# A change to a kernel

A Trainium2 kernel in Tile. Each change is traced through the code before it is run; then its result is given, and at the end why.

## The inputs

From the reference program:

~~~python
D_MODEL = 1024
BATCH = 1
SEQ = 512
DEPTH = 1
PLE_DIM = 256
D_FF = 2816
N_HEADS = 8
N_KV_HEADS = 2
HEAD_DIM = 64
HEADS_PER_GROUP = N_HEADS // N_KV_HEADS
NSA_WIDTH = N_HEADS * HEAD_DIM
KV_WIDTH = N_KV_HEADS * HEAD_DIM
S5_WIDTH = D_MODEL - NSA_WIDTH
S5_GROUP = 16
S5_GROUPS = S5_WIDTH // S5_GROUP
S5_STATE = 64
CMP_LEN = 32
CMP_STRIDE = 16
CMP_HIDDEN = 256
SEL_BLOCK = 64
SEL_TOPK = 16
WINDOW = 512
Q_BLOCK = 128
ROPE_THETA = 10000.0
RMS_EPS = 1e-6
NEG = -1e30
BIG = 1e9
IN_COLS = NSA_WIDTH + 6 * KV_WIDTH + 3 * N_HEADS + S5_WIDTH
kernel_name = "hybrid_nsa_s5_macaron_block"
~~~

The reference program's inputs, by name, type and shape:

~~~text
x: float32 [1, 512, 1024]
p: float32 [1, 1, 512, 256]
norm_ffn1: float32 [1, 1024]
ffn1_w1: float32 [1, 1024, 2816]
ffn1_w3: float32 [1, 1024, 2816]
ffn1_w2: float32 [1, 2816, 1024]
norm_mix: float32 [1, 1024]
w_in: float32 [1, 1024, 1816]
cmp_pe_k: float32 [1, 32, 64]
cmp_pe_v: float32 [1, 32, 64]
cmp_wk1: float32 [1, 2048, 256]
cmp_wk2: float32 [1, 256, 64]
cmp_wv1: float32 [1, 2048, 256]
cmp_wv2: float32 [1, 256, 64]
s5_a_re: float32 [1, 32, 64]
s5_a_im: float32 [1, 32, 64]
s5_log_dt: float32 [1, 32]
s5_b_re: float32 [1, 32, 64, 16]
s5_b_im: float32 [1, 32, 64, 16]
s5_c_re: float32 [1, 32, 16, 64]
s5_c_im: float32 [1, 32, 16, 64]
s5_d: float32 [1, 32, 16]
s5_w_glu: float32 [1, 512, 512]
s5_b_glu: float32 [1, 512]
w_out: float32 [1, 1024, 1024]
norm_ffn2: float32 [1, 1024]
ffn2_w1: float32 [1, 1024, 2816]
ffn2_w3: float32 [1, 1024, 2816]
ffn2_w2: float32 [1, 2816, 1024]
norm_ple: float32 [1, 1024]
w_ple_gate: float32 [1, 1024, 1024]
w_ple: float32 [1, 256, 1024]
norm_final: float32 [1024]
~~~

## The kernel

This version passes the check below. Parts that the changes do not touch are left out, as marked.

~~~python
import math
from contextlib import ExitStack, nullcontext
import numpy as np
import concourse.bass as bass
import concourse.tile as tile
from concourse import mybir
from concourse._compat import with_exitstack
F32 = mybir.dt.float32
FR = mybir.dt.float32r
BF = mybir.dt.bfloat16
I32 = mybir.dt.int32
AF = mybir.ActivationFunctionType
OP = mybir.AluOpType
AX = mybir.AxisListType
D_MODEL = 1024
SEQ = 512
PLE_DIM = 256
D_FF = 2816
KT = D_MODEL // 128
FT_N = D_FF // 128
CHUNKS = [range(0, 6), range(6, 12), range(12, 17), range(17, 22)]
UNIT = 1024
NEG = -1e30
MAGIC = 12582912.0
LOG2E = 1.4426950408889634
NG = 32
GC = 4
NCH = NG // GC
def _ffn_order():
    order = []
    for c, fl in enumerate(CHUNKS):
        order.append(("up", fl[0]))
        if c:
            order.append(("down", c - 1))
        order.extend(("up", f) for f in fl[1:])
    order.append(("down", len(CHUNKS) - 1))
    return order
FFN_ORDER = _ffn_order()
def _unit_widths():
    w = []
    def ffn():
        for kind, i in FFN_ORDER:
            w.extend([UNIT, UNIT] if kind == "up" else [UNIT] * len(CHUNKS[i]))
# ... lines 44 to 53 left out
UNIT_W = _unit_widths()
UNIT_OFF = np.concatenate([[0], np.cumsum(UNIT_W)]).tolist()
@with_exitstack
def block_kernel(ctx: ExitStack, tc: tile.TileContext, a: dict, out: bass.AP):
    nc = tc.nc
    V, S, G, PE = nc.vector, nc.scalar, nc.gpsimd, nc.tensor
    PS = bass.MemoryType.PSUM
    pers = ctx.enter_context(tc.tile_pool(name="pers", bufs=1, side="right"))
    ring = ctx.enter_context(tc.tile_pool(name="ring", bufs=1, side="right"))
    psum = ctx.enter_context(tc.tile_pool(name="psum", bufs=2, space=PS))
    dram = ctx.enter_context(tc.tile_pool(name="dram", bufs=1, space=bass.MemoryType.DRAM))
    def pad(pool, n):
        if n:
            pool.tile([128, n // 4], F32, name="pad", bufs=1)
    def bank(tag, shape=(128, 512), dt=F32):
        return psum.tile(list(shape), dt, tag=tag, name="ps_" + tag)
    h = pers.tile([128, KT, SEQ], F32, name="h")
    pad(pers, PADS[0])
    xv = a["xT"].rearrange("(k p) t -> p k t", p=128)
    gains = pers.tile([128, 4, KT], F32, name="gains")
    raws, loads = {}, {}
    def load_unit(i, q, parts=None):
        w = UNIT_W[i]
        raw = ring.tile([128, UNIT], F32, tag="raw", name="raw", bufs=4)
        src = a["wpack"][128 * UNIT_OFF[i]:128 * UNIT_OFF[i + 1]]
        raws[i] = raw
        if parts is None:
            loads[i] = q.dma_start(raw[:, :w], src.rearrange("(p c) -> p c", c=w))
            return None
        src = src.rearrange("(n p c) -> n p c", p=128, n=len(parts))
        return [lambda c=c, i=i: q.dma_start(raw[:, c], src[i]) for i, c in enumerate(parts)]
    PARTS = [slice(i * 256, i * 256 + 256) for i in range(UNIT // 256)]
    w0, w1 = (load_unit(i, nc.sync, PARTS) for i in range(2))
# ... lines 87 to 95 left out
    ident = pers.tile([128, 128], F32, name="ident")
    nc.sync.dma_start(ident, a["ident"])
    identb = pers.tile([128, 128], BF, name="identb")
    G.tensor_copy(identb, ident)
    ones = pers.tile([128, 128], F32, name="ones")
    G.memset(ones, 1.0)
    pinned = tc.keep_in_program_order
    def mm(o, lhsT, rhs, start, stop, **kw):
        return PE.matmul(o, lhsT, rhs, start=start, stop=stop, **kw)
    unit_i = [0]
    wz = ring.tile([128, UNIT], FR, tag="hi", name="wz", bufs=3)[:, :SEQ // 2].bitcast(BF)
    V.memset(wz, 0.0)
    cold = bank("D")
    for i in range(COLD):
        pinned(mm(cold, wz[:, :128], wz, True, True))
    def unit(raw_only=False, keep=None, q=nc.scalar, after=None, at=None):
        i = unit_i[0] if at is None else at
        if at is None:
            unit_i[0] += 1
        w = UNIT_W[i]
        if i not in raws:
            load_unit(i, q)
        raw = raws.pop(i)
        if raw_only:
            return raw
        return split(raw, (slice(0, w),), keep, after)
    def free(i):
        return i
    def split_parts(raw, parts, keep=None, after=None, kept=free):
        pool, n = (keep, 5) if keep else (ring, 3)
        hi = pool.tile([128, UNIT], FR, tag="hi", name="hi", bufs=n)
        lo = pool.tile([128, UNIT], FR, tag="lo", name="lo", bufs=n)
        for c in parts:
            p, q = S.copy(hi[:, c], raw[:, c]), None
            with tc.issue_after(after.ins) if after else nullcontext():
                q = V.tensor_tensor(lo[:, c], raw[:, c], hi[:, c].bitcast(F32), OP.subtract)
            kept(p), kept(q)
            yield hi, lo
    def split(raw, parts=(slice(0, UNIT),), keep=None, after=None, kept=free):
        return list(split_parts(raw, parts, keep, after, kept))[-1]
    def mm3(o, wh, wl, xh, xl, first, last, kept=free):
        kept(mm(o, wh, xh, first, False))
        kept(mm(o, wh, xl, False, False))
        kept(mm(o, wl, xh, False, last))
    xpool = ctx.enter_context(tc.tile_pool(name="xpool", bufs=1))
    npool = ctx.enter_context(tc.tile_pool(name="npool", bufs=1, side="right"))
    class Norm:
        def __init__(self, gi, pool):
            self.gi = gi
            self.xh = pool.tile([128, KT, SEQ], FR, tag="xh", name="xh")
            self.xl = pool.tile([128, KT, SEQ], FR, tag="xl", name="xl")
            self.acc = npool.tile([128, SEQ], F32, tag="acc", name="acc", bufs=1)
        def split_k(self, k):
            g = gains[:, self.gi, k:k + 1]
            p = self.scaled = S.activation(self.xh[:, k, :], h[:, k, :], AF.Copy, scale=g)
            self.last = V.scalar_tensor_tensor(self.xl[:, k, :], h[:, k, :], g, self.xh[:, k, :].bitcast(F32),
                                               OP.mult, OP.subtract)
            return p, self.last
        def square(self, k, adder, tmp=None):
            if k == 0:
                return S.activation(self.acc, h[:, k, :], AF.Square)
            else:
                sq = tmp(k) if tmp else npool.tile([128, SEQ], F32, tag="sq", name="sq", bufs=1)
                S.activation(sq, h[:, k, :], AF.Square)
                adder.tensor_tensor(self.acc, self.acc, sq, OP.add)
        def feed(self, k):
            self.split_k(k)
            self.square(k, V)
        def quarter(self, r, c):
            return [[x[:, 4 * r + k, 256 * c:256 * c + 256] for x in (self.xh, self.xl)] for k in range(4)]
        def finish(self, pin=False):
            self.ri, pb = rsqrt_rows([self.acc], 4, pin)
            self.rb = npool.tile([128, SEQ], F32, tag="rb", name="rb", bufs=1)
            self.copied = V.tensor_copy(self.rb, pb)
    class Scaled(Norm):
        def __init__(self, gi, pool):
            self.gi = gi
            self.acc = npool.tile([128, SEQ], F32, tag="acc", name="acc", bufs=1)
        def feed(self, k):
            self.square(k, V)
        def spread(self, tmp, xpool, pool, pb):
            self.rb = pb
            self.xh, self.xl = (xpool.tile([128, KT, SEQ], FR, tag=n, name=n) for n in ("xh", "xl"))
            xs = [tmp() for _ in range(KT // 2)]
            def row(k):
                return xs[k // 2][:, k % 2]
            def scale(k):
                pinned(V.scalar_tensor_tensor(row(k), h[:, k, :], gains[:, self.gi, k:k + 1], pb, OP.mult, OP.mult))
                S.copy(self.xh[:, k], row(k))
            for k in range(KT + 1):
                if k < KT:
                    scale(k)
                if k:
                    self.last = pinned(V.tensor_tensor(self.xl[:, k - 1], row(k - 1),
                                                       self.xh[:, k - 1].bitcast(F32), OP.subtract))
            def quarter(r, c, i):
                return xs[2 * r + i][:, :, 256 * c:256 * c + 256]
            def combine(n, a, b, op):
                t = tmp().rearrange("p a (b c) -> p (a b) c", c=256)
                with tc.issue_after(self.last.ins):
                    for i in range(2):
                        V.tensor_tensor(t[:, 2 * i:2 * i + 2], a(i), b(i), op)
                hi = pool.tile([128, 4, 256], FR, name=f"sh{n}")
                lo = pool.tile([128, 4, 256], FR, name=f"sl{n}")
                S.copy(hi, t)
                V.tensor_tensor(lo, t, hi.bitcast(F32), OP.subtract)
                return [(hi[:, k], lo[:, k]) for k in range(4)], lambda i: t[:, 2 * i:2 * i + 2]
# ... lines 203 to 207 left out
            self.t = s1, s2, s3, s4
    def rsqrt_rows(parts, nb, pin=False, beside=None):
        steps = rsqrt_steps(parts, nb, pin, beside=beside)
        next(steps)
        return next(steps)
    def rsqrt_steps(parts, nb, pin=False, pin_last=False, beside=None):
        st = bank("D", (128, 4))[:, :nb] if isinstance(parts, list) else parts
        for b in range(nb if isinstance(parts, list) else 0):
            for i, t in enumerate(parts):
                p = mm(st[:, b:b + 1], t[:, b * 128:(b + 1) * 128], ones[:, 0:1], i == 0, i == len(parts) - 1)
                if pin and b + i == 0:
                    pinned(p)
        ms, ri, t = (npool.tile([128, 4], F32, tag=n, name=n, bufs=2)[:, :nb] for n in ("ms", "ri", "nt"))
        p = V.tensor_scalar(ms, st, 1.0 / D_MODEL, 1e-6, OP.mult, OP.add)
        if beside:
            pinned(p)
        G.tensor_tensor(ri, ms, negh[:, :nb], OP.pow)
        if beside:
            beside()
        V.tensor_tensor(t, ri, ri, OP.mult)
        V.scalar_tensor_tensor(t, t, -0.5, ms, OP.mult, OP.mult)
        V.scalar_tensor_tensor(ri, t, 1.5, ri, OP.add, OP.mult)
        dg = npool.tile([128, 4, 128], F32, tag="dg", name="dg")[:, :nb]
        for b in range(nb):
            V.tensor_scalar(dg[:, b, :], ident, ri[:, b:b + 1], None, OP.mult)
        yield
        pb = bank("D")[:, :nb * 128]
        p = mm(pb, ones, dg.rearrange("p b t -> p (b t)"), True, True)
        if pin_last:
            pinned(p)
        if beside:
            pb2 = bank("C")[:, :nb * 128]
            pinned(mm(pb2, ones, dg.rearrange("p b t -> p (b t)"), True, True))
            yield pb, pb2
        yield ri, pb
    def dump_h():
        for k in range(KT):
            nc.sync.dma_start(out.rearrange("(k p) t -> p k t", p=128)[:, k, :], h[:, k, :])
    negh = pers.tile([128, 4], F32, name="negh")
    G.memset(negh, -0.5)
    def ffn(nrm, done, pools, plain, bg=None, first=None):
        wait = next(bg) if bg else None
        fast = bg is None
        with ExitStack() as fctx:
            hp, fp, cp, xp = pools
            hid, ahead = {}, []
            def hidden(f, t3):
                hq = hp.tile([128, 2, SEQ], FR, tag="hq", name="hq")
                hh, hl = hq[:, 0], hq[:, 1]
                if fast or f >= plain:
                    S.copy(hh, t3)
                else:
                    V.tensor_copy(hh, t3)
                V.tensor_tensor(hl, t3, hh.bitcast(F32), OP.subtract)
                hid[f] = (hh, hl)
            def up_fast(f):
# ... lines 264 to 266 left out
                s13 = cp.tile([128, 2, 512], F32, tag="s13", name="s13", bufs=1)
# ... lines 268 to 270 left out
                aa = xp.tile([128, 2, 512], FR, tag="aa", name="aa")
# ... lines 272 to 275 left out
                s24 = cp.tile([128, 2, 512], F32, tag="s24", name="s24", bufs=1)
# ... lines 277 to 282 left out
                def product(o, w, half, x, first):
                    for k in range(4):
                        sl = slice(512 * half + k * 128, 512 * half + (k + 1) * 128)
                        for i, (a_, b_) in enumerate(((0, 0), (0, 1), (1, 0))):
                            mm(o, w[a_][:, sl], x[k][b_], first and k + i == 0, k == 3 and i == 2,
                               skip_group_check=True)
                def copied(n, o):
                    t = cp.tile([128, 256], F32, tag=n, name=n)
                    S.copy(t, o)
                    return t
# ... lines 293 to 296 left out
                def seventh():
                    product(zy[:, lo], u1, 0, nrm.t[2], True)
                    p[7] = copied("p7", zy[:, lo])
                def fifth():
                    product(zz[:, lo], u1, 1, nrm.t[0], False)
                    p[5] = copied("p5", zz[:, lo])
                for step in (fifth, seventh) if fast and f == plain else (seventh, fifth):
                    step()
                p7, p5 = p[7], p[5]
# ... lines 306 to 308 left out
                t1 = fp.tile([128, SEQ], F32, tag="t1", name="t1")
                t3 = fp.tile([128, SEQ], F32, tag="t3", name="t3")
                e = cp.tile([128, 256], F32, tag="e", name="e")
# ... lines 312 to 322 left out
            def paced(t3):
                if bg and wait is not None:
                    state["step"] = pace.tile([128, 1], F32, tag="step", name="step", bufs=3)
                    V.tensor_copy(state["step"], t3[:, 0:1])
            def renorm(k):
                row = k, k + KT // 2
                xs = [fp.tile([128, SEQ], F32, tag=n, name="xr") for n in ("t1", "t3")]
                raw = ring.tile([128, 2, SEQ], F32, tag="raw", name="xraw", bufs=4)
                for i, k_ in enumerate(row):
                    nc.sync.dma_start(raw[:, i], xv[:, k_, :])
                for i, (k_, t) in enumerate(zip(row, xs)):
                    V.scalar_tensor_tensor(t, raw[:, i], gains[:, nrm.gi, k_:k_ + 1], nrm.rb, OP.mult, OP.mult)
                    S.copy(nrm.xh[:, k_, :], t)
                    V.tensor_tensor(nrm.xl[:, k_, :], t, nrm.xh[:, k_, :].bitcast(F32), OP.subtract)
                c = slice(0, 256), slice(256, 512)
                t = xp.tile([128, 4, 256], F32, tag="aa", name="xt")
                sums = [xp.tile([128, 4, 256], FR, name=f"{n}{k}") for n in ("sh", "sl")]
# ... lines 340 to 347 left out
            def up_pair():
                w00, w01, w10 = (unit(after=a_) for a_ in (None, nrm.last, nrm.last))
                z = [[bank("A"), bank("B")] for _ in range(2)]
                def part(f, j, w, k, i):
                    sl = slice(k * 128, (k + 1) * 128)
                    x_ = (nrm.xh, nrm.xl, nrm.xh)[i]
                    pinned(mm(z[f][j], w[i // 2][:, sl], x_[:, k, :], k + i == 0, k == KT - 1 and i == 2))
                def row(fs, k):
                    for f, j, w, n in ((0, 0, w00, 3), (0, 1, w01, 2), (1, 0, w10, 2)):
                        for i in range(n if f in fs else 0):
                            part(f, j, w, k, i)
# ... lines 359 to 369 left out
            def gate(f, z):
                t1 = fp.tile([128, SEQ], F32, tag="t1", name="t1")
                t3 = fp.tile([128, SEQ], F32, tag="t3", name="t3")
                S.activation(t1, z[0], AF.Silu)
                V.tensor_tensor(t3, t1, z[1], OP.mult)
                hidden(f, t3)
                paced(t3)
            def up(f):
# ... lines 378 to 390 left out
                if f == 0:
                    ahead.append(split(unit(True), kept=pinned))
                    p = pinned(nrm.square(0, V))
                    with tc.issue_after(p.ins):
                        for k in range(1, KT):
                            nrm.square(k, V, lambda k: fp.tile([128, SEQ], F32, tag=("t1", "t3")[k % 2], name="sq"))
# ... lines 397 to 401 left out
                t1 = fp.tile([128, SEQ], F32, tag="t1", name="t1")
                t3 = fp.tile([128, SEQ], F32, tag="t3", name="t3")
# ... lines 404 to 433 left out
            for kind, i in FFN_ORDER:
                if kind == "up":
                    up(i)
                    for _ in range(4):
                        if wait is not None and i >= wait:
                            wait = next(bg, None)
                else:
# ... lines 441 to 443 left out
    s5i = dram.tile([128, NG, 256], F32, tag="s5i", name="s5i")
    fd, cd, sd = (s5i[:, :, i:j] for i, j in ((0, 128), (128, 192), (192, 256)))
    s5o = dram.tile([128, NG, 256], F32, tag="s5o", name="s5o")
    md, gd = (s5o[:, :, i:j] for i, j in ((0, 128), (128, 256)))
    r8 = pers.tile([128, NG], F32, name="r8")
    def s5_constants(sp, late_pool):
        yield 3
        if True:
            def paced(by=None):
                seen = late_pool.tile([128, 1], F32, tag="seen", name="seen")
                return tc.issue_after(G.tensor_copy(seen, state["step"] if by is None else by).ins)
            def t32(name, n=1):
                return sp.tile([128, n, NG], F32, name=name) if n > 1 else sp.tile([128, NG], F32, name=name)
            def late(dst, src):
                with tc.issue_after(loads[7].ins):
                    nc.scalar.dma_start(dst, src)
            prm = t32("prm", 3)
            late(prm, a["s5_prm"])
            bx = sp.tile([128, 2, NG, 16], F32, tag="bx", name="bx")
            late(bx, a["s5_b"])
            cx = sp.tile([128, 2, NG, 16], F32, name="cx")
            late(cx, a["s5_c"])
            dk = sp.tile([16, NG], F32, name="dk")
            late(dk, a["s5_dT"])
            sgn = late_pool.tile([128, 2], F32, name="sgn")
# ... lines 469 to 471 left out
            def exp(dst, src, w):
                xc, kk, f, p = (sp.tile([128, w], F32, tag=f"ex{i}", name=f"ex{i}") for i in range(4))
                ii = sp.tile([128, w], I32, tag="exi", name="exi")
# ... lines 475 to 486 left out
            PI = (3.140625, 9.67502593994140625e-4, 1.50995798977e-7)
            def reduce_pi(x, k, ph, mult):
                V.tensor_scalar(k, ph, 1.0 / (mult * math.pi), MAGIC, OP.mult, OP.add)
                V.tensor_scalar(k, k, -MAGIC, None, OP.add)
                src = ph
                for c in PI:
                    V.scalar_tensor_tensor(x, k, -c * mult, src, OP.mult, OP.add)
                    src = x
# ... lines 495 to 505 left out
            J = 9
            ph, px, kk, z = t32("ph", J), t32("px", J), t32("pk", J), t32("pz", J)
            sn, cs = (late_pool.tile([128, J, NG], F32, name=n) for n in ("sn", "cs"))
# ... lines 509 to 566 left out
            dd = sp.tile([16, NG, 16], F32, name="dd")
            V.tensor_tensor(dd, ident[:16, None, :16].to_broadcast([16, NG, 16]),
                            dk[:, :, None].to_broadcast([16, NG, 16]), OP.mult)
            b2 = sp.tile([128, 2, NG, 16], F32, name="b2")
            bt = sp.tile([128, NG, 16], F32, tag="bt", name="bt")
            def bc(t):
                return t[:, :, None].to_broadcast([128, NG, 16])
# ... lines 574 to 582 left out
            zz = late_pool.tile([128, 1, 112], F32, tag="zz", name="zz")
# ... lines 584 to 588 left out
            ft = sp.tile([128, NG, 8, 16], F32, tag="big0", name="ft")
# ... lines 590 to 599 left out
            fs = late_pool.tile([128, NG, 128], F32, tag="big1", name="fs")
# ... lines 601 to 606 left out
            gt = sp.tile([128, NG, 9, 16], F32, tag="big0", name="gt")
            cp = sp.tile([128, NG, 16], F32, name="cp")
            ct = sp.tile([128, NG, 16], F32, tag="bt", name="ct")
# ... lines 610 to 622 left out
            kt = late_pool.tile([16, NG, 128], F32, tag="big1", name="kt")
# ... lines 624 to 637 left out
            tcs = late_pool.tile([128, 2, NG, 64], F32, tag="big1", name="tcs")
            tc_, ts_ = tcs[:, 0], tcs[:, 1]
            w1 = late_pool.tile([128, NG, 32], F32, tag="bx", name="w1")
# ... lines 641 to 664 left out
    pace = ctx.enter_context(tc.tile_pool(name="pace", bufs=1, side="right"))
    def feed_next(gi, pool=xpool, kind=Norm):
        def done(m):
            if m == 0:
                state["n"] = kind(gi, pool)
            state["n"].feed(m)
        return done
# ... lines 672 to 674 left out
    for k in range(KT):
        if k % 2 == 0:
            first[0] = next(steps[0])
        for p in n1.split_k(k):
            pinned(p)
        if k % 2 == 0:
            first[1] = next(steps[1])
    with ExitStack() as f1:
        hp1 = f1.enter_context(tc.tile_pool(name="hid", bufs=7, reuse_waits="tile"))
        pad(pace, PADS[4])
        fp1 = f1.enter_context(tc.tile_pool(name="ffn", bufs=2, side="right", reuse_waits="tile"))
        s5d = f1.enter_context(tc.tile_pool(name="s5d", bufs=1, side="right", reuse_waits="tile"))
        s5c = ExitStack()
        sp = s5c.enter_context(tc.tile_pool(name="s5c", bufs=1, side="right", reuse_waits="tile"))
        def combos(fctx):
            s5c.close()
            n1.t = [], [], [], []
            pool = fctx.enter_context(tc.tile_pool(name="sums", bufs=1, reuse_waits="tile"))
            pad(pool, XSHIFT)
            beside = fctx.enter_context(tc.tile_pool(name="combos", bufs=1, reuse_waits="tile"))
            pad(beside, 512 - XSHIFT)
            return pool, beside
        bg = s5_constants(sp, s5d)
        ffn(n1, feed_next(1), (hp1, fp1, None, combos), PLAIN[0], bg, first)
# ... lines 699 to 704 left out
    ud = dram.tile([512, 8, 64], F32, tag="ud", name="ud")
    qd = dram.tile([2, 128, 2, SEQ], F32, tag="qd", name="qd")
    kd = dram.tile([128, 2, SEQ], F32, tag="kd", name="kd")
    kcd = dram.tile([64, 2, SEQ], F32, tag="kcd", name="kcd")
    vcd = dram.tile([2, 64, SEQ], F32, tag="vcd", name="vcd")
    def mixer(ctx):
        mp = ctx.enter_context(tc.tile_pool(name="mix", bufs=1, reuse_waits="tile"))
        KA = mp.tile([128, 4, SEQ], FR, name="KA")
        KB = mp.tile([128, 4, SEQ], FR, name="KB")
        VL = mp.tile([128, 4, 4, 128], FR, name="VL")
        VLc = mp.tile([128, 2, 128], FR, name="VLc")
        KAc = mp.tile([128, 192], FR, name="KAc")
        ind = mp.tile([128, 128], FR, name="ind")
        pad(mp, 128)
        gp1 = mp.tile([128, 4, 24], F32, name="gp1")
        maskq = mp.tile([128, 128], BF, name="maskq")
        maskk = mp.tile([128, 128], BF, name="maskk")
        cmq = mp.tile([128, 4, 32], BF, name="cmq")
        for dst, n in ((maskq, "maskq"), (maskk, "maskk"), (cmq, "cmaskq"), (ind[64:128], "ind")):
            G.dma_start(dst, a[n])
        sel = mp.tile([48, 8], F32, name="sel")
        nc.sync.dma_start(sel, a["sel"])
        orow = mp.tile([48, 3], F32, name="orow")
        nc.sync.dma_start(orow, a["orow"])
        pe = mp.tile([128, 2, 16], F32, name="pe")
        nc.sync.dma_start(pe, a["pe"])
        w2 = mp.tile([128, 2, 2, 64], F32, name="w2")
        nc.sync.dma_start(w2, a["cmp_w2"])
        bglu = mp.tile([128, 4], F32, name="bglu")
        nc.sync.dma_start(bglu, a["b_glu"])
        zero = mp.tile([128, 1], F32, name="zero")
        pad(mp, PADS[1])
        G.memset(zero, 0.0)
        tp = ctx.enter_context(tc.tile_pool(name="tmp", bufs=1, reuse_waits="tile"))
        s5x = ExitStack()
        s5w = s5x.enter_context(tc.tile_pool(name="s5w", bufs=2, reuse_waits="tile"))
        def fills():
            for br in range(2):
                V.tensor_copy(KB[64:112, 2 * br:2 * br + 2, :],
                              orow[:, br + 1:br + 2, None].to_broadcast([48, 2, SEQ]))
            V.tensor_scalar(bglu, bglu, 0.5, None, OP.mult)
            V.tensor_copy(VLc.rearrange("p g d -> p (g d)"), zero[:, 0:1].to_broadcast([128, 256]))
            V.tensor_copy(KAc, zero[:, 0:1].to_broadcast([128, 192]))
        at = {}
        for name, n in (("k", 2), ("q0", 2), ("u", 4), ("q1", 2), ("kc", 1), ("vc", 1), ("v", 3), ("cmp", 8),
                        ("glu", 2)):
            at[name] = iter(range(unit_i[0], unit_i[0] + n))
            unit_i[0] += n
        def proj(name, tag="A", beside=None):
            wu = unit(at=next(at[name]))
            o = bank(tag)
            for k in range(KT):
                sl = slice(k * 128, (k + 1) * 128)
                for j, (w_, x_) in enumerate(((0, nm.xh), (0, nm.xl), (1, nm.xh))):
                    p = mm(o, wu[w_][:, sl], x_[:, k, :], k + j == 0, k == KT - 1 and j == 2)
                    if beside is not None:
                        pinned(p)
                if beside and k in beside:
                    beside[k]()
            return o
        table = []
        def act(*args, **kw):
            with tc.issue_after(table[0].ins):
                S.activation(*args, **kw)
        def gelu2(o, x, w, tag):
            t = (npool if tag == "acc" else tp).tile([128, SEQ], F32, tag=tag, name="gt", bufs=1)[:, :w]
            act(t, x, AF.Square)
            V.scalar_tensor_tensor(t, t, 1 / 0.044715, x, OP.add, OP.mult)
            act(t, t, AF.Tanh, scale=math.sqrt(2 / math.pi) * 0.044715)
            V.scalar_tensor_tensor(o, t, 1.0, x, OP.add, OP.mult)
        def s5_input():
            norm = rsqrt_steps([nm.acc], 4, True, True)
            out = []
            def spread():
                nm.ri, pb = next(norm)
                nm.rb = npool.tile([128, SEQ], F32, tag="rb", name="rb", bufs=1)
                c = V.tensor_copy(nm.rb, pb)
                for t, raw in zip((cosr, sinr), ropes):
                    V.tensor_tensor(t, raw, nm.rb, OP.mult)
                with tc.issue_after(c.ins):
                    fills()
            sides = {SUMS_U: lambda: next(norm)}, {CAST_U: spread}, {}, None
            for m in range(4):
                out.append(proj("u", TU[m % 2], sides[m]))
                for i in (() if m == 0 else (0, 1) if m == 1 else (m,)):
                    ut = mp.tile([128, 8, 64], F32, tag="ut", name="ut", bufs=2)
# ... lines 791 to 793 left out
                if m % 2:
                    hf = m // 2
                    for s_ in range(8):
                        nc.sync.dma_start(u8[16 * s_:16 * s_ + 16, 16 * hf:16 * hf + 16],
                                          ud[256 * hf:256 * hf + 256, s_].rearrange("(g i) c -> i g c", i=16))
                yield
        turn = mp.tile([128, 2, SEQ], F32, tag="turn", name="turn")
        cosr, sinr = turn[:, 0], turn[:, 1]
        ropes = []
        for i in range(2):
            raw = tp.tile([128, SEQ], F32, tag=f"r{i + 1}", name="rope")
            nc.gpsimd.dma_start(raw, a["rope"][:, i])
            ropes.append(raw)
        u8 = s5w.tile([128, NG, 64], F32, tag="u8", name="u8", bufs=1)
        zs = [s5w.tile([128, 2, GC, 64], F32, name="z", bufs=1, tag=f"z{i}") for i in range(2)]
        for z in zs:
            G.memset(z[:, :, :, 0:1], 0.0)
        def s5_in(j):
            si_ = s5w.tile([128, GC, 256], F32, tag="si", name="si", bufs=3)
            G.dma_start(si_, s5i[:, GC * j:GC * j + GC])
            so = s5w.tile([128, GC, 384], F32, tag="so", name="so")
            G.dma_start(so[:, :, 0:256], s5o[:, GC * j:GC * j + GC])
            co, si = si_[:, :, 128:192], si_[:, :, 192:256]
            w = bank(TW, (128, GC, 64))
            for g in range(GC):
                mm(w[:, g], si_[:, g, 0:128], u8[:, GC * j + g], True, True)
            t1, t2 = (s5w.tile([128, GC, 64], F32, tag=n, name=n, bufs=1) for n in ("t1", "t2"))
# ... lines 821 to 824 left out
            vv = s5w.tile([128, GC, 64], F32, tag="vv", name="vv", bufs=1)
            for g in range(GC):
                V.tensor_tensor_scan(vv[:, g], r8[:, GC * j + g:GC * j + g + 1].to_broadcast([128, 64]), t1[:, g],
                                     0.0, OP.mult, OP.add)
            z = zs[j % 2]
            cs_ = si_.rearrange("p g (a c) -> p a g c", c=64)[:, 2:4, :, 0:63]
            V.tensor_tensor(z[:, :, :, 1:64], vv[:, None, :, 0:63].to_broadcast([128, 2, GC, 63]), cs_, OP.mult)
            return so, z
        def swapped(so, after):
            with tc.issue_after(after.ins):
                for r in (0, 64):
                    S.copy(so[64 - r:128 - r, :, 256:384], so[r:r + 64, :, 128:256])
        def s5_out(j, yc, so, z, back=False):
            y = bank(TY, (128, GC // 2, 128))
            for i in range(GC // 2):
                for n, lhs in ((2, z[:, 1]), (1, z[:, 0]), (0, u8[:, GC * j:GC * j + GC])):
                    for p in range(2):
                        g = 2 * i + p
                        q = mm(y[64 * p:64 * p + 64, i], lhs[:, g], so[:, g, 128 * n:128 * n + 128], n == 2, n == 0)
                        if back or g or n < 2:
                            pinned(q)
            for p in range(2):
                dst = yc[:, :, 64 * (j % 2):64 * (j % 2) + 64].rearrange("c t (i p o) -> p c i t o", p=2, o=16)[p]
                last = S.copy(dst, y[64 * p:64 * p + 64].rearrange("c i (t o) -> c i t o", o=16))
            return last
        def s5_back(m, yc):
            p = bank(TP, (128, 64, 8))
            for t in range(8):
                PE.transpose(p[:, :, t], yc[:, t], ident[:64, :64])
            if m < 2:
                yt = mp.tile([128, SEQ], F32, tag="ut", name="yt", bufs=2)
            else:
                yt = npool.tile([128, SEQ], F32, tag=("sq", "dg")[m - 2], name="yt", bufs=1)
            S.copy(yt, p.rearrange("p c t -> p (c t)"))
            yts.append(yt)
        yts = []
        def s5_all():
# ... lines 862 to 864 left out
            for j in range(NCH):
                nxt = s5_in(j + 1) if j + 1 < NCH else None
                yield
                if j % 2 == 0:
                    ysb = s5w.tile([64, 8, 128], F32, tag="ysb", name="ysb", bufs=1)
# ... lines 870 to 876 left out
        def rotary(name, dst, tag):
# ... lines 878 to 880 left out
            a1, b1, a2, b2 = (tp.tile([128, SEQ], F32, tag=n, name=n) for n in ("r1", "rb1", "r2", "r3"))
# ... lines 882 to 890 left out
        def keys():
            yield from rotary("k", kd, "A")
            halves = slice(0, 64), slice(64, 128)
            kfs = [mp.tile([128, SEQ], F32, tag="ra", name="kf", bufs=2) for _ in range(2)]
# ... lines 895 to 904 left out
        def cmp_kv():
            o = proj("kc")
            ta = mp.tile([128, SEQ], F32, tag="ra", name="ra", bufs=2)
            tb = tp.tile([128, SEQ], F32, tag="rb1", name="rb1")
# ... lines 909 to 917 left out
            ta = mp.tile([128, SEQ], F32, tag="ra", name="ra", bufs=2)
# ... lines 919 to 921 left out
        def v_gates():
            wv = [unit(at=i) for i in at["v"]]
            for b in range(4):
                o = bank("A")
                ov = o[:, :280]
                for k in range(KT):
# ... lines 928 to 932 left out
                    mm(ov, nm.xl[:, k, xs], wt[0][:, sl], False, k == KT - 1)
                r1 = nm.ri[:, b:b + 1]
                pv = o[:, 0:256].rearrange("p (r d) -> p r d", r=4)
                S.activation(VL[:, b, :, 0:64], pv, AF.Copy, scale=r1)
                V.scalar_tensor_tensor(VL[:, b, :, 64:128], pv, r1, VL[:, b, :, 0:64].bitcast(F32),
                                       OP.mult, OP.subtract)
# ... lines 939 to 942 left out
        def windows(src, i, dst):
            ev = []
            for g in range(2):
                st = tp.tile([128, SEQ], F32, tag=f"r{g + 1}", name="cst")
# ... lines 947 to 950 left out
            sp = []
            for half, t in enumerate(dst):
                t = t.rearrange("p (l g j) -> p l g j", l=8, g=2)
                for g in range(2):
# ... lines 955 to 958 left out
        def cmp_all():
            kt = [tp.tile([128, SEQ], F32, tag=n, name="cs") for n in ("rb1", "r3")]
# ... lines 961 to 979 left out
            KBc = state["KBc"] = mp.tile([128, 4, 2, 128], FR, tag="turn", name="KBc")
            G.dma_start(KBc.rearrange("p q g j -> p (q g j)"), a["kbc"])
            ht = tp.tile([128, SEQ], F32, tag="r3", name="ht")[:, :256]
# ... lines 983 to 986 left out
            hid = npool.tile([128, SEQ], F32, tag="acc", name="chid", bufs=1)[:, :256].rearrange("p (m c) -> p m c", m=2)
# ... lines 988 to 1006 left out
        def glu():
# ... lines 1008 to 1012 left out
            for k in range(4):
                for p, n in ((yh, "eh"), (yl, "el")):
                    p.append(ap_.tile([128, 512], FR, tag=n, name="y" + n, bufs=4))
                S.copy(yh[k], yts[k])
                V.tensor_tensor(yl[k], yts[k], yh[k].bitcast(F32), OP.subtract)
            for m in range(4):
# ... lines 1019 to 1025 left out
                sg = mp.tile([128, SEQ], F32, tag="ra", name="sg", bufs=2)
# ... lines 1027 to 1051 left out
        nmax = mp.tile([128, 4, 3, 8], F32, name="nmax")
        den = mp.tile([128, 4, 3, 8], F32, name="den")
        def queries(qb):
            tq = slice(qb * 128, (qb + 1) * 128)
            def make():
                pool = mp if qb > 1 else ap_
                QA, QB = (pool.tile([128, 8, 128], FR, tag=n, name=n, bufs=2) for n in ("QA", "QB"))
                if qb > 1:
                    S.copy(QB[64:128], ind[64:128, None, :].bitcast(F32).to_broadcast([64, 8, 128]))
                else:
                    G.dma_start(QB[64:128], ind[64:128, None, :].to_broadcast([64, 8, 128]))
                envs[qb].update(QA=QA, QB=QB)
                return QA, QB
            if qb == 3:
                QA, QB = make()
            qf = mp.tile([128, 4, 128], F32, tag="ra", name="qf", bufs=2)
            halves = slice(0, 64), slice(64, 128)
            def load(i):
                nc.sync.dma_start(qf[halves[i]], qd[i].rearrange("(h r) a t -> (r a) h t", h=4)[:, :, tq])
            load(0)
            if qb < 3:
                load(1)
                yield
                QA, QB = make()
# ... lines 1076 to 1084 left out
        def scores(qb, tags="B"):
            nk = (qb + 1) * 128
            QA, QB = envs[qb]["QA"], envs[qb]["QB"]
# ... lines 1088 to 1104 left out
        def compressed(*qbs):
            for qb in qbs:
                QA, QB = envs[qb]["QA"], envs[qb]["QB"]
# ... lines 1108 to 1113 left out
                ec = ap_.tile([128, 8, 32], F32, tag="ec", name="ec", bufs=1)
# ... lines 1115 to 1123 left out
        def shifts(q0, q1):
            n = 24 * (q1 - q0)
            cc = tp.tile([128, SEQ], FR, tag="rb1", name="cc")[:, :24 * 4].rearrange("p (q a c) -> p q a c", q=2, a=2)
            ccs.update({q0 + i: cc[:, i] for i in range(q1 - q0)})
            flat = "p q b h -> p (q b h)"
            t = tp.tile([128, SEQ], F32, tag="r3", name="lw")
# ... lines 1130 to 1150 left out
        def shift_rows(qb):
            ct = bank(CT, (48, 128))
            PE.transpose(ct, ccs[qb].rearrange("p a b -> p (a b)").bitcast(F32), ident)
            V.tensor_tensor(envs[qb]["QB"][64:112], ct[:, None, :].to_broadcast([48, 8, 128]),
                            sel[:, :, None].to_broadcast([48, 8, 128]), OP.mult)
        def values(qb, env):
            tq = slice(qb * 128, (qb + 1) * 128)
            QA, QB = env["QA"], env["QB"]
            for g in range(2):
# ... lines 1160 to 1164 left out
                for i, (br, kb) in enumerate(blocks):
# ... lines 1166 to 1179 left out
                    e = ap_.tile([128, 512], F32, tag="e", name="e", bufs=3)
                    eh = ap_.tile([128, 512], FR, tag="eh", name="eh", bufs=4)
# ... lines 1182 to 1186 left out
                    el = ap_.tile([128, 512], FR, tag="el", name="el", bufs=4)
# ... lines 1188 to 1194 left out
                t = ap_.tile([64, 2, 2, 128], F32, tag="pt", name="pt", bufs=1)
                S.copy(t.rearrange("p a b q -> p (a b q)"), po[64:128])
                o2 = ap_.tile([128, 2, 128], F32, tag="o2", name="o2")
# ... lines 1198 to 1203 left out
        oh = xpool.tile([128, KT, SEQ], FR, tag="xh", name="oh")
        ol = xpool.tile([128, KT, SEQ], FR, tag="xl", name="ol")
# ... lines 1206 to 1211 left out
        for step in PLAN.split():
            if step == "close":
                s5x.close()
                ap_ = ctx.enter_context(tc.tile_pool(name="att", bufs=2, reuse_waits="tile"))
# ... lines 1216 to 1229 left out
    x2pool = x2.enter_context(tc.tile_pool(name="xpool2", bufs=1, reuse_waits="tile"))
    pad(x2pool, XSHIFT)
    x2pad = x2.enter_context(tc.tile_pool(name="xpad2", bufs=1))
    pad(x2pad, 512 - XSHIFT)
    hp2 = x2.enter_context(tc.tile_pool(name="hid2", bufs=7, reuse_waits="tile"))
    fp2 = x2.enter_context(tc.tile_pool(name="ffn2", bufs=2, reuse_waits="tile"))
    pp = fp2.tile([128, 2, 512], F32, tag="s13", name="pp", bufs=1)
    nc.sync.dma_start(pp, a["pT"].rearrange("(k p) t -> p k t", p=128))
    ph = fp2.tile([128, 2, 512], FR, tag="s24", name="ph", bufs=1)
    pl = x2pool.tile([128, 2, 512], FR, tag="aa", name="pl")
# ... lines 1240 to 1250 left out
    pled = dram.tile([D_MODEL, SEQ], F32, tag="pled", name="pled")
    norm2 = rsqrt_steps([n2.acc], 4, True, True)
    for m in range(KT):
# ... lines 1254 to 1256 left out
        for k in range(2):
# ... lines 1258 to 1263 left out
            if (m, k) == NORM_AT[1]:
                _, pb2 = next(norm2)
                n2.spread(lambda: hp2.tile([128, 2, SEQ], F32, tag="hq", name="xn"), xpool, x2pool, pb2)
        et = fp2.tile([128, SEQ], F32, tag=("t1", "t3")[m % 2], name="et")
# ... lines 1268 to 1272 left out
    with tc.tile_pool(name="gate", bufs=2, reuse_waits="tile") as gp:
        pad(gp, PADS[2])
        gf = gp.tile([128, KT], F32, tag="gf", name="gf", bufs=1)
        gp.tile([128, PADS[3] // 4], F32, name="gpad", bufs=1)
        ple = gp.tile([128, KT, SEQ], F32, tag="ple", name="ple", bufs=1)
# ... lines 1278 to 1280 left out
        acc = npool.tile([128, SEQ], F32, tag="acc", name="accf", bufs=1)
        hg = gp.tile([128, POOLED, SEQ], F32, tag="hg", name="hg", bufs=1)
        inv = gp.tile([128, SEQ // 2], F32, tag="inv", name="inv", bufs=1)
        wz = gp.tile([128, SEQ], BF, tag="wz", name="wz", bufs=1)
        G.memset(wz, 0.0)
        ov = out.rearrange("(k p) t -> p k t", p=128)
        def products(i, wu, cs, kept=free, beside={}):
            o = bank("AB"[i % 2])[:, :cs.stop - cs.start]
            for k in range(KT):
                sl = slice(k * 128, (k + 1) * 128)
                for j, (w_, x_) in enumerate(((0, ng.xh), (0, ng.xl), (1, ng.xh))):
                    kept(mm(o, wu[w_][:, sl], x_[:, k, cs], k + j == 0, k == KT - 1 and j == 2))
                if k in beside:
                    beside[k]()
            return o
        def gated(i, o, cs, kept=free, beside={}):
            n = cs.stop - cs.start
            t = gp.tile([128, SEQ], F32, tag="gt", name="gt")[:, :n]
# ... lines 1299 to 1307 left out
            sq = gp.tile([128, SEQ], F32, tag="gsq", name="gsq")[:, :n]
# ... lines 1309 to 1313 left out
            return sq
        def final(m, cs, pb, kept=free):
            kept(V.scalar_tensor_tensor(ple[:, m, cs], h[:, m, cs], gf[:, m:m + 1], pb, OP.mult, OP.mult))
        def gained(m, cs):
            S.activation(hg[:, m, cs], h[:, m, cs], AF.Copy, scale=gf[:, m:m + 1])
        def final_pool(m, cs, pb):
            G.tensor_tensor(ple[:, m, cs], hg[:, m, cs], pb, OP.mult)
        def store(m, cs, q):
            q.dma_start(ov[:, m:m + 2, cs], ple[:, m:m + 2, cs])
# ... lines 1323 to 1334 left out
        def ends(n):
            def emit():
                for m in [m for _, m in zip(range(n), rest)]:
                    final(m, c0, got[0], pinned)
            return emit
# ... lines 1340 to 1344 left out
        def sums(t, first):
            for b in range(2):
                pinned(mm(st[:, b:b + 1], t[:, b * 128:(b + 1) * 128], ones[:, 0:1], first and not b,
                          not first and b == 1, skip_group_check=True))
        def warm(n):
            o = bank("C")
            for _ in range(n):
                pinned(mm(o, wz[:, :128], wz, True, True))
        sums(acc[:, c1], True)
        warm(WARM[0])
        sq = gated(7, os[7], c1, pinned, {"gt": ends(E[1]), "h": ends(E[2])})
# ... lines 1356 to 1359 left out
        pb, pb1 = rsqrt_rows(st, 2, beside=ends(KT))
# ... lines 1361 to 1371 left out
POOLED = 2
COLD = 10
WARM = 9, 6
SUMS, CAST = 3, 2
SUMS_U, CAST_U = 7, 5
E = 2, 1, 3
PLAIN = 14, 2
RENORM = 12
NORM_AT = (2, 0), (4, 1)
XSHIFT = 224
CT = "D"
VT = "CB", "CB", "C", "C"
TU, TQ, TW, TY, TP = "AD", "AA", "C", "D", "D"
TS = "AB", "AB", "BC", "BBBBBBBBBCBCBCBC"
GT = "acc", "acc", "acc", "r1"
PLAN = """u u u k s s u k k q s q s k Q p3 s s s k s Q s t3 t3 s t3 z t3 s s t3 s p3 s z c t3 t3 s s t3 t3 s g t3 c g t3 g t3
# ... lines 1388 to 1391 left out
DEBUG_STOP = None
PADS = 320, 0, 224, 24832, 60
# ... lines 1394 to 1396 left out
    def add(arr):
        units.append(np.ascontiguousarray(arr, dtype=f32).reshape(-1))
    def up_tile(w, f):
        add(w[:, f * 128:(f + 1) * 128].reshape(KT, 128, 128).transpose(1, 0, 2))
    def m_major(w, ms, ks):
        tiles = [w[k * 128:(k + 1) * 128, m * 128:(m + 1) * 128] for m in ms for k in ks]
        for i in range(0, len(tiles), 8):
            add(np.concatenate(tiles[i:i + 8], axis=1))
    def half_tiles(w, v, f):
        for ws, hs in (((w, v), (0, 1)), ((v, w), (0, 1))):
            add(np.concatenate([t[512 * hf:512 * hf + 512, f * 128:(f + 1) * 128].reshape(4, 128, 128)
                                .transpose(1, 0, 2) for t, hf in zip(ws, hs)], axis=1))
    def ffn(w1, w3, w2, plain=FT_N):
        for kind, i in FFN_ORDER:
            if kind == "up" and i >= plain:
                half_tiles(w1, w3, i)
            elif kind == "up":
                up_tile(w1, i)
                up_tile(w3, i)
            else:
                m_major(w2, range(KT), CHUNKS[i])
# ... lines 1418 to 1453 left out
def _pairs(v, axis):
    return np.take(v, np.arange(64).reshape(2, 32).T.reshape(-1), axis=axis)
def _rope_tables():
    inv = np.float32(10000.0) ** (-np.arange(32, dtype=np.float32) / np.float32(32))
    ang = np.arange(SEQ, dtype=np.float32)[None, :] * inv.astype(np.float32)[:, None]
    t = np.stack([np.cos(ang.astype(np.float64)), np.sin(ang.astype(np.float64))], axis=1).astype(np.float32)
    return np.tile(t, (4, 1, 1))
# ... lines 1461 to 1483 left out
    def dup(v):
        return np.concatenate([v, v], axis=0)
# ... lines 1486 to 1489 left out
    def pair(r, i):
        return c(np.stack([np.concatenate([r, i], axis=0), np.concatenate([i, r], axis=0)], axis=1))
# ... lines 1492 to 1522 left out
def kernel(**inputs):
    import concourse.bacc as bacc
    from concourse.bass_utils import run_bass_kernel_spmd
    arrays = prep(inputs)
    nc = bacc.Bacc("TRN2", target_bir_lowering=False, num_devices=1)
    aps = {n: nc.dram_tensor("in_" + n, v.shape, mybir.dt.from_np(v.dtype), kind="ExternalInput").ap()
           for n, v in arrays.items()}
    out = nc.dram_tensor("out_0", (D_MODEL, SEQ), F32, kind="ExternalOutput").ap()
    with tile.TileContext(nc, schedule_with_timeline_sim=True) as tc:
        block_kernel(tc, aps, out)
    r = run_bass_kernel_spmd(nc, [{"in_" + n: v for n, v in arrays.items()}], core_ids=[0])
    return np.ascontiguousarray(r.results[0]["out_0"].T)[None]
~~~

## The check

Each version is built for the chip and then run in the instruction-level simulator with its race detector on. The run must end, and the outputs must be finite and agree with the reference within bounds. A version can fail by a data race, a semaphore race, a deadlock, NaN or inf, wrong values, a read of memory that it has not written, or a refusal by the build. The simulator fills memory that was never written with NaN and refuses most reads of bytes that still belong to an earlier tile. Tile gives a tile its slot at its first write; tiles of one tag take their slots in the order in which the code first writes them, while other ready work may be reordered; a deadlock over slots is found when the kernel is built. The race detector takes semaphore waits and drains, with what follows from them, as order. Queue order serves between TensorE's matmuls and transposes, except in the row-tile case below; on another engine it does not order a compute instruction's write after an earlier compute instruction's read, whatever the distance. It also counts as data races, when nothing orders them, two engines on one PSUM bank and 32-partition quadrant, reads included; two matmuls from different row tiles of one tiling mode into one bank and quadrant; and two Pool instructions in which different Q7 cores both read or both write the same 16 partitions, the cores being counted from each operand's start partition. A wait on an engine's compute instruction covers its earlier compute instructions. Most reads of SBUF or PSUM bytes last written under another tensor's name are refused, padding included.

## Change 1, to the kernel above

~~~diff
--- before.py
+++ after.py
@@ -97,7 +97,8 @@
     nc.sync.dma_start(ident, a["ident"])
     identb = pers.tile([128, 128], BF, name="identb")
     G.tensor_copy(identb, ident)
-    ones = pers.tile([128, 128], F32, name="ones")
+    onesr = pers.tile([128, 128], FR, name="ones")
+    ones = onesr.bitcast(F32)
     G.memset(ones, 1.0)
     pinned = tc.keep_in_program_order
     def mm(o, lhsT, rhs, start, stop, **kw):
@@ -227,14 +228,26 @@
         V.tensor_tensor(t, ri, ri, OP.mult)
         V.scalar_tensor_tensor(t, t, -0.5, ms, OP.mult, OP.mult)
         V.scalar_tensor_tensor(ri, t, 1.5, ri, OP.add, OP.mult)
-        dg = npool.tile([128, 4, 128], F32, tag="dg", name="dg")[:, :nb]
+        split_rows = not beside and nb == 4
+        dg = npool.tile([128, 4, 128], FR if split_rows else F32, tag="dg", name="dg")[:, :nb]
+        if split_rows:
+            rh, rl = (npool.tile([128, 4], d, tag=n, name=n, bufs=1) for n, d in (("rh", FR), ("rl", F32)))
+            dl = npool.tile([128, 4, 128], FR, tag="sq", name="dl", bufs=1)
+            V.tensor_copy(rh, ri)
+            V.tensor_tensor(rl, ri, rh.bitcast(F32), OP.subtract)
+            for b in range(nb):
+                S.activation(dl[:, b, :], ident, AF.Copy, scale=rl[:, b:b + 1])
         for b in range(nb):
-            V.tensor_scalar(dg[:, b, :], ident, ri[:, b:b + 1], None, OP.mult)
+            V.tensor_scalar(dg[:, b, :], ident, (rh.bitcast(F32) if split_rows else ri)[:, b:b + 1], None, OP.mult)
         yield
         pb = bank("D")[:, :nb * 128]
-        p = mm(pb, ones, dg.rearrange("p b t -> p (b t)"), True, True)
+        if split_rows:
+            ps = [mm(pb, onesr, x.rearrange("p b t -> p (b t)"), i == 0, i == 1) for i, x in enumerate((dg, dl))]
+        else:
+            ps = [mm(pb, ones, dg.rearrange("p b t -> p (b t)"), True, True)]
         if pin_last:
-            pinned(p)
+            for p in ps:
+                pinned(p)
         if beside:
             pb2 = bank("C")[:, :nb * 128]
             pinned(mm(pb2, ones, dg.rearrange("p b t -> p (b t)"), True, True))
@@ -816,7 +829,8 @@
             co, si = si_[:, :, 128:192], si_[:, :, 192:256]
             w = bank(TW, (128, GC, 64))
             for g in range(GC):
-                mm(w[:, g], si_[:, g, 0:128], u8[:, GC * j + g], True, True)
+                for r in (0, 64):
+                    mm(w[r:r + 64, g], si_[:, g, r:r + 64], u8[:, GC * j + g], True, True)
             t1, t2 = (s5w.tile([128, GC, 64], F32, tag=n, name=n, bufs=1) for n in ("t1", "t2"))
             V.tensor_tensor(t1, w, co, OP.mult)
             V.tensor_tensor(t2[64:128], w[0:64], si[0:64], OP.mult)
~~~

### Trace

1. The hunks in order.
 - Hunk 1: `ones` becomes an F32 view of `onesr`, a [128,128] FR tile in `pers` of the same 512 bytes per partition. `G.memset(ones, 1.0)` now writes through the view.
 - Hunk 2, first part: with `not beside and nb == 4`, `dg` is FR. New tiles are `rh` (FR, [128,4]), `rl` (F32, [128,4]) and `dl` (FR, [128,4,128], tag "sq"). V fills `rh` and `rl`, S fills `dl`, and V fills `dg` from `rh`.
 - Hunk 2, second part: the broadcast into `pb` (tag "D") becomes two FR matmuls with `onesr` stationary. `pin_last` pins both.
 - Hunk 3: `s5_in` splits each matmul into `w` (tag `TW` = "C") into two of 64 output partitions.

2. Which calls take the new branch? `finish` passes 4 rows with no `beside`. `s5_input` and `norm2` call `rsqrt_steps([...], 4, True, True)`, also with no `beside`. The final call `rsqrt_rows(st, 2, beside=ends(KT))` has nb = 2 and `beside` set, so it keeps F32 `dg` with the F32 view `ones`. There the second `pb2` matmul reads the F32 `dg` as before. No path mixes an FR `dg` with F32 `ones`.

3. Data order of the split, b = 0, 2, 3. `V.tensor_copy(rh, ri)` rounds all four columns after the Newton step has written `ri`. `rl = ri - rh` is written before `S.activation(dl[:, b, :], ident, AF.Copy, scale=rl[:, b:b + 1])`. Column 0 fills dl[:,0,:], column 3 fills dl[:,3,:], so all 512 columns are written. `dg` is likewise written for b = 0..3. Every byte that the two matmuls read is written under its own tile's name, and Tile emits the cross-engine waits on tracked tiles.

4. Is the arithmetic sound? Each column of `dg` has one nonzero, `rh`, and each column of `dl` one nonzero, the rounded `rl`. Ones times each, summed over 128 rows, gives `rh + rl`. The first has start = True and the second start = False, stop = True, on the same whole bank. By the Trainium skill's PSUM page, the first clears the written bits over the bank and quadrants and sets them for its outputs, so the second adds. With N = 4·128 = 512 fp32, the output is 2048 bytes, one bank. Values stay close to the old fp32 broadcast.

5. Can tag "sq" with one slot deadlock? `dl` is 2048 bytes per partition, the size of the `sq` tiles. `Norm.square` and `Scaled.feed` finish with `sq` before the sums of `acc` feed the row statistics, so `dl` comes after those tiles. In the mixer, `s5_back` puts `yt` for m = 2 in "sq" and m = 3 in "dg". Its `dl` belongs to `s5_input`, whose second `next` comes in the second projection, before the back half. `norm2` follows, after `glu` has read the yts in `S.copy(yh[k], yts[k])`. The two pinned matmuls need only earlier V and S work. No cycle shows in the printed lines; parts of `s5_input`, `rotary` and `glu` are left out.

6. Space: `rh` and `rl` add 16 bytes each plus padding in `npool`. A total cannot be formed from the printed lines, and the growth is tiny.

7. Hunk 3, g = 0 and g = 3. For r = 0, si_[:,g,0:64] is K = 128, M = 64, output partitions 0–63; for r = 64, output partitions 64–127. `w[:, g]` is 64 columns, so four g fill 256 columns. Every element that V later reads is written. Do the two matmuls collide in one bank? Both use all 128 rows, so the row tile is the same and only the column tile differs. The skill's PSUM page allows different column tiles into one bank on disjoint partitions. First-matmul clears reach only quadrants 0–1 or 2–3, and nothing accumulates. The printed `y[64 * p:64 * p + 64, i]` has the same output partition positions, 0 and 64, which are legal. This hunk closes.

8. Operand legality of the new vector and scalar work: `rl[:, b:b+1]` and `rh.bitcast(F32)[:, b:b+1]` are [P,1] fp32 pointer scalars, all starting at partition 0. Outputs to FR SBUF tiles are rounded on write, as `S.copy(hi...)` does. `ident` is F32 and long loaded.

9. Now `onesr` as an FR matmul operand. Who writes it, and with what dtype? Only `G.memset(ones, 1.0)`, where `ones` is `onesr.bitcast(F32)`. The producer's output dtype is F32, and the consumer reads the same bytes as FR. The number 1.0 is exact in any rounding, so values would be right. The question is whether a producer that does not output FR is accepted for an FR operand.

10. Evidence in the printed code for FR operands: `hi`, `lo`, `xh`, `xl`, `hq`, `VL` are written by V or S through FR access patterns. `ind` and `KBc` come by `G.dma_start` into FR tiles, and the skill's DMA page says that a float32r destination always casts and so needs GpSimd. Constants are telling: `VLc` and `KAc` need only zeros in their first fill, yet they are filled by `V.tensor_copy(..., zero[:, 0:1].to_broadcast(...))` from an F32 `zero` memset, not by a memset through a bitcast. The FR `wz` tile that is memset through a view is read as BF, never as FR. So no printed FR matmul operand has an F32-typed writer; `onesr` would be the first.

11. Those detours fit a build check that FR matmul inputs must be produced as FR, that is rounded by their writer. The Trainium skill does not state such a check, so this is an inference from how the FR constants are made. If it exists, it refuses at the first `mm(pb, onesr, ...)`, on every schedule.

12. Weighing: the split rows, slot reuse, PSUM accumulation and column tiles close. The one open place is `onesr`, written as F32 by a Pool memset and consumed as float32r. A builder refusal is the likeliest first failure; without that check the version should run to right values.

Verdict before the run: the build refuses it (chance of passing: 39 in 100).

### Result

The version deadlocked.

~~~text
DeadlockException: Deadlock detected!
Tile so_4075 (needed by I-4076, InstDMACopy from kernel.py::828) is waiting for a slot of tag 'so' (without tag= or offset=, a tile's tag is its name) of pool 's5w' (bufs=2); all of that tag's slots are held by so_3840, so_3867.
Tile si_4171 (needed by I-4172, InstDMACopy from kernel.py::826) is waiting for a slot of tag 'si' (without tag= or offset=, a tile's tag is its name) of pool 's5w' (bufs=3); all of that tag's slots are held by si_3838, si_3865, si_4073.
Tile hi_3892 (needed by I-3894, InstTensorCopy from kernel.py::130) is waiting for a slot of tag 'hi' (without tag= or offset=, a tile's tag is its name) of pool 'ring' (bufs=3); all of that tag's slots are held by hi_3718, hi_3775, hi_3809.
Tile raw_4104 (needed by I-4105, InstDMACopy from kernel.py::81) is waiting for a slot of tag 'raw' (without tag= or offset=, a tile's tag is its name) of pool 'ring' (bufs=4); all of that tag's slots are held by raw_3890, raw_3932, raw_3981, raw_4030.
If the tiles on a line above must be live at the same time, raise bufs= for their tag or give some of them another tag.
  line 1545, in kernel: with tile.TileContext(nc, schedule_with_timeline_sim=True) as tc:
~~~

## Trying a fix

The four waits are downstream. `hi_3892` is the fourth `u` unit; counting ids, `hi_3718`, `hi_3775` and `hi_3809` are the second `u`, third `u` and first `k` units, so the second never finished. With it, `y` cannot follow in tag D, which keeps `so_3840`, `so_3867` and the `si` tiles; the four `raw` tiles await `hi`. No listed wait explains that unit. It contains the `pb` broadcast at `CAST_U`, pinned through `pin_last`. The change traces both matmuls before pinning either; every other printed pin comes before the engine's next instruction. The late pin likely orders the first matmul behind the second, which already follows it in the bank. Each matmul must be pinned as it is made; `norm2` uses the same line.

~~~diff
--- before.py
+++ after.py
@@ -243,9 +243,11 @@
         pb = bank("D")[:, :nb * 128]
         if split_rows:
-            ps = [mm(pb, onesr, x.rearrange("p b t -> p (b t)"), i == 0, i == 1) for i, x in enumerate((dg, dl))]
+            for i, x in enumerate((dg, dl)):
+                p = mm(pb, onesr, x.rearrange("p b t -> p (b t)"), i == 0, i == 1)
+                if pin_last:
+                    pinned(p)
         else:
-            ps = [mm(pb, ones, dg.rearrange("p b t -> p (b t)"), True, True)]
-        if pin_last:
-            for p in ps:
+            p = mm(pb, ones, dg.rearrange("p b t -> p (b t)"), True, True)
+            if pin_last:
                 pinned(p)
         if beside:
~~~

Each broadcast matmul is now pinned before the next is traced, the pattern that the projections already use, so the second `u` unit should finish and release `hi`, then `so` and `si`. No tile, byte or instruction is added. Two doubts remain: how the late pin acts is inferred from where the kernel stops, and the deadlock may have hidden a refusal of `onesr`, which a memset fills through its F32 view. Chance of passing: 57 in 100.

The patched version passed the check.

The run confirms the cure: with each matmul pinned as it is made, the build ends and the outputs agree; the patched version was not run on a chip. It gives up no part of the change. One link given before the run was wrong: the tiles `si_3838` and `si_3865` do not wait for `y`. Their printed readers are all in `s5_in`, whose matmuls into `w` also read `u8`, and the first half of `u8` is loaded only after the second `u` unit. The run does not show how a late pin acts inside `keep_in_program_order`, and the match of `hi` numbers to units guessed at left-out lines such as 791 to 793. The column split of `w` was not tested alone.

## Why change 1 failed

The first matmul's pin was made after the second matmul, which must follow it in the bank, had been traced. A pin made before its engine's next instruction is traced avoids this. The body of `keep_in_program_order` is not printed; the rule rests on the repair, whose only effect is when the pins are made. Operands, flags and tiles stayed as they were.

In the starting kernel the broadcast was one matmul, pinned at once, so no later matmul of the same bank stood between it and its pin. The message's `bufs=` hint points at victims.

On a chip. The build stops while the instructions are being ordered, so no program exists and nothing reaches a chip.

The trace in hindsight. Step 5 went wrong: "The two pinned matmuls need only earlier V and S work." It looked only at slots and operands, and assumed that pinning after the list was built equals pinning at creation. Step 1 noted that `pin_last` pins both and step 4 noted the accumulation, but neither asked when each pin is made.

The printed code gave a warning: for TensorE, `kept(mm(...))`, `pinned(mm(...))` and `p = mm(...)` followed by its pin all pin before the next matmul is traced. The delayed pins in `split_parts` and after `n1.split_k(k)` cover one S and one V instruction, not two on one engine.

Steps 11 and 12 leaned on a guessed build check against `onesr` written through an F32 view. The patched version still has that memset and both FR matmuls and is not refused. Step 12 was also wrong to call `onesr` "The one open place", since the pins were open too, and to say that "without that check the version should run to right values": the deadlock came from the pins, not from `onesr`.

To carry over. When one pinned TensorE matmul becomes an accumulating pair, check that each `keep_in_program_order` call comes before the next matmul of the pair is traced, as at the other pinned matmuls of the kernel. When many tags are reported full, find the oldest held tile and the stalled stream that should release it.
